# A change to a kernel

A Trainium2 kernel in Tile. Each change is traced through the code before it is run; then its result is given, and at the end why.

## The inputs

From the reference program:

~~~python
D_MODEL = 1024
BATCH = 1
SEQ = 512
DEPTH = 2
GRID_W = 64
CTX_LEN = 256
N_MIXERS = 2
N_RET_LAYERS = (DEPTH + 1) // 2
N_DIFF_LAYERS = DEPTH // 2
RET_HEADS = 4
RET_DK = D_MODEL // RET_HEADS
RET_DV = 2 * RET_DK
RET_CHUNK = 128
RET_IN = 2 * RET_HEADS * RET_DK + 3 * RET_HEADS * RET_DV
DIFF_HEADS = 8
DIFF_D = D_MODEL // (2 * DIFF_HEADS)
DIFF_Q_BLOCK = 128
FFN_HIDDEN = ((8 * D_MODEL // 3 + 127) // 128) * 128
CONV_W = 3
ROPE_BASE = 10000.0
EPS = 1e-6
kernel_name = "hybrid_retention_diffattn_dit"
_drawn_inputs = setup_inputs
def setup_inputs(seed: int = 0) -> dict:
    key = jax.random.key(seed)
    ks = jax.random.split(key, 24)
    f32 = jnp.float32
    nrm = lambda k, s, sc: jax.random.normal(k, s, f32) * sc
    base_logit = jnp.log(2.0 ** (5.0 + jnp.arange(RET_HEADS, dtype=f32)) - 1.0)
    return {
        "x": nrm(ks[0], (BATCH, SEQ, D_MODEL), 1.0),
        "c": nrm(ks[1], (BATCH, D_MODEL), 1.0),
        "ctx": nrm(ks[2], (BATCH, CTX_LEN, D_MODEL), 1.0),
        "c_ctx": nrm(ks[3], (D_MODEL,), 1.0),
        "ada_w": nrm(ks[4], (DEPTH, D_MODEL, 6 * D_MODEL), 0.5 * D_MODEL ** -0.5),
        "ada_b": nrm(ks[5], (DEPTH, 6 * D_MODEL), 0.02),
        "norm_g": 1.0 + nrm(ks[6], (DEPTH, 4, D_MODEL), 0.1),
        "ret_w_in": nrm(ks[7], (N_RET_LAYERS, D_MODEL, RET_IN), D_MODEL ** -0.5),
        "ret_w_out": nrm(ks[8], (N_RET_LAYERS, RET_HEADS * RET_DV, D_MODEL), (RET_HEADS * RET_DV) ** -0.5),
        "ret_decay_f": base_logit + nrm(ks[9], (N_RET_LAYERS, RET_HEADS), 0.05),
        "ret_decay_b": base_logit + nrm(ks[10], (N_RET_LAYERS, RET_HEADS), 0.05),
        "diff_w_in": nrm(ks[11], (N_DIFF_LAYERS, D_MODEL, 3 * D_MODEL), D_MODEL ** -0.5),
        "diff_w_out": nrm(ks[12], (N_DIFF_LAYERS, D_MODEL, D_MODEL), D_MODEL ** -0.5),
        "diff_lq1": nrm(ks[13], (N_DIFF_LAYERS, DIFF_D), 0.1),
        "diff_lk1": nrm(ks[14], (N_DIFF_LAYERS, DIFF_D), 0.1),
        "diff_lq2": nrm(ks[15], (N_DIFF_LAYERS, DIFF_D), 0.1),
        "diff_lk2": nrm(ks[16], (N_DIFF_LAYERS, DIFF_D), 0.1),
        "diff_subln": 1.0 + nrm(ks[17], (N_DIFF_LAYERS, 2 * DIFF_D), 0.1),
        "ffn_w_up": nrm(ks[18], (DEPTH, D_MODEL, 2 * FFN_HIDDEN), D_MODEL ** -0.5),
        "ffn_conv_w": nrm(ks[19], (DEPTH, CONV_W, FFN_HIDDEN), CONV_W ** -0.5),
        "ffn_conv_b": nrm(ks[20], (DEPTH, FFN_HIDDEN), 0.02),
        "ffn_w_down": nrm(ks[21], (DEPTH, FFN_HIDDEN, D_MODEL), FFN_HIDDEN ** -0.5),
    }
def setup_inputs(seed=0):
    import zlib
    import numpy as np
    out = dict(_drawn_inputs(seed))
    spreads = {}
    factors = {'diff_lq1': 4.972,
     'diff_lk1': 7.7,
     'diff_lq2': 4.893,
     'diff_lk2': 6.9,
     'ffn_conv_b': 7.842}
    for name, (base, spread) in spreads.items():
        noise = np.random.default_rng([zlib.crc32(name.encode()), seed]).standard_normal(out[name].shape)
        drawn = base * np.exp(spread * noise) if base else spread * noise
        out[name] = __import__('jax').numpy.asarray(drawn.astype(out[name].dtype))
    for name, factor in factors.items():
        out[name] = (out[name] * factor).astype(out[name].dtype)
    return out
~~~

## The kernel

This version passes the check below. Parts that the changes do not touch are left out, as marked.

~~~python
import math
from contextlib import ExitStack
import concourse.bass as bass
import concourse.tile as tile
from concourse import mybir
from concourse.masks import make_identity
from concourse._compat import with_exitstack
F32 = mybir.dt.float32
F32R = mybir.dt.float32r
BF16 = mybir.dt.bfloat16
AF = mybir.ActivationFunctionType
ALU = mybir.AluOpType
AX = mybir.AxisListType
PSUM = bass.MemoryType.PSUM
DRAM = bass.MemoryType.DRAM
P = 128
D = 1024
KT = 8
SEQ = 512
CTX = 256
NF = 22
EPS = 1e-6
AHEAD = 300
LAM_INIT = 0.8 - 0.6 * math.exp(-0.3)
@with_exitstack
def tile_hybrid_backbone(ctx: ExitStack, tc: tile.TileContext, A, out, dbg=None):
    nc = tc.nc
    ctx.enter_context(tc.manual_schedule(engines={mybir.EngineType.SP, mybir.EngineType.PE}))
    cst = ctx.enter_context(tc.tile_pool(name="cst", bufs=1))
    wp = ctx.enter_context(tc.tile_pool(name="wp", bufs=1))
    sp = ctx.enter_context(tc.tile_pool(name="sp", bufs=1))
    stp = ctx.enter_context(tc.tile_pool(name="stp", bufs=1))
    dr = ctx.enter_context(tc.tile_pool(name="dr", bufs=1, space=DRAM))
    def s2(dt=F32, shape=(P, 512), name="s2"):
        return sp.tile(list(shape), dt, tag="s2", name=name, bufs=31)
    def s6(dt=F32, shape=(P, 1536), name="s6"):
        return sp.tile(list(shape), dt, tag="s6", name=name, bufs=16)
    def t2(shape=(P, 512), dt=F32, name="t2"):
        return sp.tile(list(shape), dt, tag="t2", name=name, bufs=6)
# ... lines 40 to 46 left out
    def load_raw(src, big=False):
        raw = s6(name="wraw")[:, :1024] if big else wp.tile([P, 1024], F32, tag="wraw", name="wraw", bufs=3)
        nc.sync.dma_start(out=raw if len(src.shape) == 2 else raw.rearrange("p (a b) -> p a b", a=2), in_=src)
        return raw
    class W:
        def __init__(self, src, late=False, eng=None, big=False):
            raw = load_raw(src, big)
            with tc.high_priority(offset=AHEAD):
                self.make(raw, late, eng)
        def make(self, raw, late, eng):
            if late == "s6":
                self.n = 1024
                self.H, self.L = [s6(F32R, name="wlH")], [s6(F32R, name="wlL")]
                split(self.H[0][:, :1024], self.L[0][:, :1024], raw, eng)
            elif late:
                self.n = 512
                self.H = [s2(F32R, name="wlH") for _ in range(2)]
                self.L = [s2(F32R, name="wlL") for _ in range(2)]
                for i in range(2):
                    split(self.H[i], self.L[i], raw[:, i * 512 : i * 512 + 512], eng)
            else:
                self.n = 1024
                self.H = [wp.tile([P, 1024], F32R, tag="wH", name="wH", bufs=2)]
                self.L = [wp.tile([P, 1024], F32R, tag="wL", name="wL", bufs=2)]
                split(self.H[0], self.L[0], raw, eng)
        def __call__(self, c, n):
            i, o = divmod(c, self.n)
            return self.H[i][:, o : o + n], self.L[i][:, o : o + n]
    def mm3(ps, l, r, first, last):
        nc.tensor.matmul(ps, l[0], r[0], start=first, stop=False)
        nc.tensor.matmul(ps, l[0], r[1], start=False, stop=False)
        nc.tensor.matmul(ps, l[1], r[0], start=False, stop=last)
# ... lines 79 to 84 left out
    csil = cst.tile([P, KT, 2], F32, name="csil")
# ... lines 86 to 90 left out
    sel = cst.tile([4, 2], F32, name="sel")
    adab = cst.tile([P, 2, 6, KT], F32, name="adab")
    gn = cst.tile([P, 2, 4, KT], F32, name="gn")
    cw = cst.tile([P, 2, NF, 4], F32, name="cw")
# ... lines 95 to 112 left out
    h1d = dr.tile([768, D], F32, name="h1d")
# ... lines 114 to 135 left out
        if chunk in (1, 4):
            nc.vector.scalar_tensor_tensor(out=m, in0=m, scalar=1.0, in1=gn[:, layer, 0 if chunk == 1 else 2, :],
                                           op0=ALU.add, op1=ALU.mult)
        if chunk in (2, 5):
# ... lines 140 to 142 left out
        ps = psp.tile([P, 512], F32, tag="b", name="psg")
# ... lines 144 to 147 left out
    def load_gate(layer, chunk, v):
        i = layer * 4 + (0 if chunk == 2 else 2) + v
        g = [s2(name="G"), s2(name="G")]
        row = gd[i].rearrange("a b -> (a b)")
# ... lines 152 to 154 left out
    class UT:
# ... lines 156 to 161 left out
        def part(self, p, k):
            if p == "c" or isinstance(p, int) and p >= 4:
                a, n = (0, 256) if p == "c" else ((p - 4) * P, P)
                o = slice((k % 2) * 256 + a, (k % 2) * 256 + a + n)
                return self.slot(16 + k // 2)[:, o], self.slot(20 + k // 2)[:, o]
            o = slice(p * P, (p + 1) * P) if isinstance(p, int) else {
                "x": slice(0, 512), "g0": slice(0, 256), "g1": slice(256, 512)}[p]
            return self.slot(k)[:, o], self.slot(8 + k)[:, o]
# ... lines 170 to 182 left out
    def to_u(ps, n, k, u, p, layer, sub_i, v):
        H, L = u.part(p, k)
        uf = t2((P, n), name="uf")
        modulated(uf, ps, k, layer, sub_i, v)
        split(H, L, uf)
    def norm_pair(psp, u, p, xn, layer, sub_i, tag="b"):
# ... lines 189 to 197 left out
    def proj_tok(psp, u, units, toks, evac, first=None):
# ... lines 199 to 208 left out
    def feat(u, w, ps, p):
        for k in range(KT):
            mm3(ps, w(k * P, P), u.part(p, k), k == 0, k == KT - 1)
    def finish_a(ps, G, hp):
        r = rstd_of(ps[0], ps[1])
        tmp = []
        for i in range(2):
            tmp.append(t2(name="ft"))
            nc.vector.tensor_tensor(out=tmp[i], in0=ps[i], in1=G[i], op=ALU.mult)
        hn = [s2(name="hn"), s2(name="hn")]
        for i in range(2):
            nc.vector.scalar_tensor_tensor(out=hn[i], in0=tmp[i], scalar=r, in1=hp[i], op0=ALU.mult, op1=ALU.add)
# ... lines 221 to 224 left out
    class FFNUp:
        def __init__(self, psp, u, layer, withc, between):
            self.psp, self.u, self.layer, self.withc, self.between = psp, u, layer, withc, between
            self.hx, self.hc, self.w, self.ps = [], [], {}, {}
        def weights(self, f, gv, late):
            if (f, gv) not in self.w:
                self.w[f, gv] = W(A["up"][self.layer, 2 * f + gv], late)
            return self.w[f, gv]
        def run(self, f, gv, p, late=False):
            for _ in self.steps(f, gv, p, late):
                pass
        def steps(self, f, gv, p, late=False):
            w = self.weights(f, gv, late)
            key = (f, gv, "c" if p == "c" else "x")
            if key not in self.ps:
                self.ps[key] = self.psp.tile([P, 512], F32, tag="b", name="psf")
            o = {"x": slice(0, 512), "g0": slice(0, 256), "g1": slice(256, 512), "c": slice(0, 256)}[p]
            for k in range(KT):
                mm3(self.ps[key][:, o], w(k * P, P), self.u.part(p, k), k == 0, k == KT - 1)
                yield
        def conv(self, f, p):
            layer = self.layer
            if p == "x":
                if f % 3 == 0:
                    self.xt = s6(shape=(P, 3, 512), name="hTx")
                self.hx.append(self.xt[:, f % 3, :])
                dst, n = self.hx[f], 512
            else:
                if f % 2 == 0:
                    self.ct = s2(shape=(P, 2, 256), name="hTc")
                self.hc.append(self.ct[:, f % 2, :])
                dst, n = self.hc[f], 256
            g, v = self.ps.pop((f, 0, p)), self.ps.pop((f, 1, p))
            w0, w1, w2, cbias = (cw[:, layer, f, i : i + 1] for i in range(4))
            c = t2(name="conv")
            nc.scalar.activation(out=c[:, :n], in_=g[:, :n], func=AF.Identity, scale=w1, bias=cbias)
            nc.vector.scalar_tensor_tensor(out=c[:, 1:n], in0=g[:, : n - 1], scalar=w0, in1=c[:, 1:n],
                                           op0=ALU.mult, op1=ALU.add)
            nc.vector.scalar_tensor_tensor(out=c[:, : n - 1], in0=g[:, 1:n], scalar=w2, in1=c[:, : n - 1],
                                           op0=ALU.mult, op1=ALU.add)
            nc.scalar.activation(out=c[:, :n], in_=c[:, :n], func=AF.Silu)
            nc.vector.tensor_tensor(out=dst, in0=v[:, :n], in1=c[:, :n], op=ALU.mult)
        def rest(self, f0):
            parts = ("x", "c") if self.withc else ("x",)
            for f in range(f0, NF):
                for gv in range(2):
                    for p in parts:
                        self.run(f, gv, p)
                    self.between()
                for p in parts:
                    self.conv(f, p)
    def lhs_x(src):
        def at(k):
            x = src(k)
            H, L = s2(F32R, name="lxH"), s2(F32R, name="lxL")
            with tc.high_priority(offset=AHEAD):
                split(H, L, x)
            return lambda t: (H[:, t * P : (t + 1) * P], L[:, t * P : (t + 1) * P])
        return at
    def lhs_c(src):
        def at(k):
            x = src(k)
            HL = s2(F32R, (P, 2, 256), name="lcHL")
            with tc.high_priority(offset=AHEAD):
                split(HL[:, 0, :], HL[:, 1, :], x)
            return lambda t: (HL[:, 0, (t - 4) * P : (t - 3) * P], HL[:, 1, (t - 4) * P : (t - 3) * P])
        return at
    cbs = tc.tile_pool(name="cbs", bufs=1)
    cb = cbs.__enter__().tile([P, 2, 1024], F32, name="cb")
    l0 = tc.tile_pool(name="l0", bufs=1)
    l0p = l0.__enter__()
    psA = tc.tile_pool(name="psA", bufs=8, space=PSUM)
    psp = psA.__enter__()
    bank = lambda name, shape=(P, 512): psp.tile(list(shape), F32, tag="b", name=name)
# ... lines 299 to 320 stand in the diff
        nc.vector.tensor_scalar(out=adaF[:, 0, :, 1, k], in0=adaF[:, 0, :, 1, k], scalar1=1.0,
# ... lines 322 to 327 stand in the diff
        for i in range(2):
            nc.vector.tensor_scalar(out=hs[i], in0=hs[i], scalar1=r, scalar2=None, op0=ALU.mult)
    def xpose_x(k):
        ps = bank("pst")
        for t in range(4):
            nc.tensor.transpose(ps[:, t * P : (t + 1) * P], xs[t][k // 4][:, (k % 4) * P : (k % 4 + 1) * P], ident)
        return ps
    def warm(n):
        ps = bank("warm")
        for _ in range(n):
            nc.tensor.matmul(ps[:, :P], ones, ones, start=True, stop=True)
    warm(13)
    ada_w(0)
    xs = [load_h(tok_src(t)) for t in range(4)]
    for dst, src in ((sel, "sel"), (adab, "adab"), (gn, "gn")):
        nc.sync.dma_start(out=dst, in_=A[src])
# ... lines 344 to 377 stand in the diff
        scale_in(xs[t])
    gates = {}
    def silu_to(t, ps):
        gates[t] = s2(name="gate")
        nc.scalar.activation(out=gates[t], in_=ps, func=AF.Silu)
    for t in range(4):
        silu_to(t, gpx[t])
    def first_ctx():
        norm_pair(psp, U, "c", xs[4:6], 0, 0)
    def first_gate_ctx():
        for t in (4, 5):
            ps = bank("psa")
            for k in range(KT):
                mm3(ps, U.part(t, k), gw[k // 2]((k % 2) * 512, 512), k == 0, k == KT - 1)
            silu_to(t, ps)
    rcos = l0p.tile([P, 512], F32, name="rcos")
    rsin = l0p.tile([P, 512], F32, name="rsin")
    def constants():
        nc.sync.dma_start(out=cw, in_=A["cw"])
        nc.sync.dma_start(out=subg, in_=A["subln"])
        nc.scalar.activation(out=subg, in_=subg, func=AF.Copy, scale=1.0 - LAM_INIT)
        nc.sync.dma_start(out=rcos, in_=A["rope0"][0])
        nc.sync.dma_start(out=rsin, in_=A["rope0"][1])
        lq = t2((P, 256), name="lq")
        nc.sync.dma_start(out=lq, in_=A["lql"].rearrange("a b -> (a b)").partition_broadcast(P))
# ... lines 403 to 407 left out
        nc.vector.tensor_reduce(out=ls[:, 0:2], in_=lj[:, :128].rearrange("p (a b) -> p a b", a=2), axis=AX.X, op=ALU.add)
        nc.gpsimd.tensor_tensor(out=ls[:, 2:4], in0=etile[:, 0:2], in1=ls[:, 0:2], op=ALU.pow)
        nc.vector.tensor_tensor(out=ls[:, 4:5], in0=ls[:, 3:4], in1=ls[:, 2:3], op=ALU.subtract)
        nc.vector.tensor_scalar(out=nlam, in0=ls[:, 4:5], scalar1=-LAM_INIT, scalar2=None, op0=ALU.add)
        dec = st(name="dec")
        nc.sync.dma_start(out=dec, in_=A["decay"].partition_broadcast(P))
# ... lines 414 to 417 left out
        nc.vector.tensor_scalar(out=z2, in0=z, scalar1=2.0, scalar2=None, op0=ALU.add)
# ... lines 419 to 421 left out
        nc.vector.tensor_scalar(out=ac, in0=z2, scalar1=2.0 / 19, scalar2=2.0 / 17, op0=ALU.mult, op1=ALU.add)
        for n in range(15, 0, -2):
            nc.vector.tensor_tensor(out=ac, in0=ac, in1=z2, op=ALU.mult)
            nc.vector.tensor_scalar(out=ac, in0=ac, scalar1=2.0 / n, scalar2=None, op0=ALU.add)
        nc.vector.tensor_tensor(out=ac, in0=ac, in1=z, op=ALU.mult)
        nc.vector.scalar_tensor_tensor(out=ac, in0=nd, scalar=0.0, in1=ac, op0=ALU.max, op1=ALU.add)
        nc.vector.tensor_scalar(out=lg, in0=ac, scalar1=-1.0, scalar2=None, op0=ALU.mult)
        nc.sync.dma_start(out=cb, in_=A["cvec"].rearrange("a b -> (a b)").partition_broadcast(P))
        for v in range(2):
            nc.scalar.activation(out=cb[:, v, :], in_=cb[:, v, :], func=AF.Silu)
    ada_list = [(0, c, f, (0, 1)) for c in (2, 3, 4, 5) for f in range(KT)]
    ada_list += [(1, c, f, (0, 1) if c < 2 else (0,)) for c in range(6) for f in range(KT)]
    ada_at = [0]
    grows = []
    def ada_next(n=1):
        for _ in range(n):
            i = ada_at[0]
            if i >= len(ada_list):
                return
            ada_at[0] += 1
            layer, c, f, vecs = ada_list[i]
            ada_unit(cb, layer, c, f, vecs, i)
            if f == KT - 1:
                for v in vecs:
                    ada_finish(layer, c, v)
                    if c in (2, 5):
                        grows.append((layer, c, v))
# ... lines 449 to 451 left out
    def y_out(h, yg):
        for fp in range(2):
            ps = bank("psy", (P, 2, 256))
            for f in range(2):
                for t in range(2):
                    ff = 2 * fp + f
                    nc.tensor.transpose(ps[:, f, t * P : (t + 1) * P], yg[4 + t][:, ff * P : (ff + 1) * P], ident)
            o = t2((P, 2, 256), name="yo")
            nc.scalar.activation(out=o, in_=ps, func=AF.Copy)
            for f in range(2):
                nc.gpsimd.dma_start(out=yTd[h * 4 + 2 * fp + f, :, 512:768], in_=o[:, f, :])
        for f in range(4):
            ps = bank("psy")
            for t in range(4):
                nc.tensor.transpose(ps[:, t * P : (t + 1) * P], yg[t][:, f * P : (f + 1) * P], ident)
            o = t2(name="yo")
            nc.scalar.activation(out=o, in_=ps, func=AF.Copy)
            nc.gpsimd.dma_start(out=yTd[h * 4 + f, :, 0:512], in_=o)
    prev_y = None
    for h in range(4):
        w0 = h * 16
        qk = []
        for qi in range(2):
            px = [bank("psqx") for _ in range(2)]
            pc = bank("psqc", (P, 2, 256))
            for c in range(2):
# ... lines 478 to 486 left out
                if prev_y is not None and c == 0:
                    y_out(h - 1, prev_y)
                    prev_y = None
            hl = []
            for c in range(2):
# ... lines 492 to 495 left out
                H, L = s2(F32R, name="qxH"), s2(F32R, name="qxL")
# ... lines 497 to 506 left out
        for d in range(2):
            M = l0p.tile([P, 768], F32, tag=f"M{d}", name=f"M{d}")
            nc.sync.dma_start(out=M, in_=A["dtab"][d])
            nc.scalar.activation(out=M, in_=M, func=AF.Exp, scale=lg[:, 4 * d + h : 4 * d + h + 1])
# ... lines 511 to 516 left out
            Ms.append(M)
        if h > 0:
            gates = {}
            proj_tok(psp, U, [win[w0 + i] for i in range(4)], range(6), silu_to, gfirst)
# ... lines 521 to 523 left out
        if h == 0:
            gates = {}
            proj_tok(psp, U, [win[w0 + 12 + i] for i in range(4)], range(6), silu_to)
        pk = [[s6(F32R, name="PH"), s6(F32R, name="PL"), s6(F32R, name="PH"), s6(F32R, name="PL")] for _ in range(2)]
# ... lines 528 to 532 left out
        def put(d, key, ps, i0, n, m0):
            pi, o = offs[d][key]
            H, L = pk[d][2 * pi][:, o : o + n], pk[d][2 * pi + 1][:, o : o + n]
            tmp = t2(name="ptmp")
            nc.vector.scalar_tensor_tensor(out=tmp[:, :n], in0=ps[:, i0 : i0 + n], scalar=1.0 / 16.0,
                                           in1=Ms[d][:, m0 : m0 + n], op0=ALU.mult, op1=ALU.mult)
            split(H, L, tmp[:, :n])
            blk[d][key] = (H, L, i0)
        for j in range(6):
            ps = bank("pss")
            js = slice((j % 4) * P, (j % 4 + 1) * P)
            kk = [(kx[c][0][:, js], kx[c][1][:, js]) if j < 4 else (kcH[:, c, js], kcL[:, c, js]) for c in range(2)]
            for c in range(2):
                mm3(ps, kk[c], qx[c], c == 0, c == 1)
            if j < 4:
                put(0, ("x", j), ps, P * j, 512 - P * j, 0)
                put(1, ("x", j), ps, 0, P * j + P, 640 - P * j)
                continue
            c_ = j - 4
            psc = bank("pssc")
            for c in range(2):
                mm3(psc[:, :256], kk[c], (qcH[:, c, :], qcL[:, c, :]), c == 0, c == 1)
# ... lines 555 to 559 left out
        def split_v(t, ps):
            H, L = s2(F32R, name="vH"), s2(F32R, name="vL")
            nc.scalar.activation(out=H, in_=ps, func=AF.Copy)
            sub(L, ps, H.bitcast(F32))
            V[t] = (H, L)
        proj_tok(psp, U, [win[w0 + 8 + i] for i in range(4)], (4, 5, 0, 1, 2, 3), split_v)
        def retain(d, i, gate):
# ... lines 567 to 573 left out
            ps = bank("pso")
            for n, (key, j) in enumerate(terms):
                H, L, i0 = blk[d][key]
                o = ii * P - i0
                mm3(ps, (H[:, o : o + P], L[:, o : o + P]), V[j], n == 0, n == len(terms) - 1)
# ... lines 579 to 581 left out
            rsq(s[:, 1:2], s[:, 0:1], 512, 1)
            nc.vector.scalar_tensor_tensor(out=gate, in0=ps, scalar=s[:, 1:2], in1=gate, op0=ALU.mult, op1=ALU.mult)
        for i in (4, 5, 0, 1, 2, 3):
            retain(0, i, yg[i])
        if h > 0:
            gates = {}
            proj_tok(psp, U, [win[w0 + 12 + i] for i in range(4)], range(6), silu_to)
        for i in (4, 5, 3, 2, 1, 0):
            retain(1, i, gates[i])
            nc.vector.tensor_tensor(out=yg[i], in0=yg[i], in1=gates[i], op=ALU.add)
        prev_y = yg
    def load_y(src, lo, hi):
        def at(k):
            y = s2(name="yin")
            nc.sync.dma_start(out=y[:, : hi - lo], in_=src[k, :, lo:hi])
# ... lines 597 to 609 stand in the diff
                    if t == 3:
                        hook()
                    pss[t] = [bank("pso") for _ in range(2)]
                run(t, k, w, lt)
            if k >= nk - 6:
                hp.append(load_h(prev(len(hp))))
        last = [(k, W(unit(k), "s6" if k == nk - 1 else False), lx(k)) for k in (nk - 2, nk - 1)]
        Gc = load_gate(0, chunk, 1)
        wcs, lcs = [], {}
        def ahead(k):
            for j in range(min(k + 3, nk - 1) + 1):
                if j not in lcs:
                    lcs[j] = lc(j)
                if j == len(wcs) and j <= k + 2:
                    wcs.append(W(unit(j), j % 3 == 2 if seven else "s6" if j % 2 == 0 else False))
        ahead(0)
        for t in range(4):
            for k, w, lt in last:
                run(t, k, w, lt)
        u = Seven() if seven else UT()
        hs, xn = {}, {}
        def fin(t):
            hs[t] = finish_a(pss[t], G, hp[t])
        def sc(t):
            xn[t] = scaled(hs[t], t < 4)
        def tr(g):
            norm_pair(psp, u, f"g{g}", [xn[2 * g], xn[2 * g + 1]], layer, sub_i)
        fin(0)
        fin(1)
        def keep(t):
            store(dst_x(t), hs[t])
# ... lines 641 to 646 stand in the diff
            side[8] = lambda: tr(1)
        for t in (4, 5):
            pss[t] = [bank("pso") for _ in range(2)]
        first = None
        for k in range(nk):
            ahead(k)
            if k in side:
# ... lines 654 to 660 stand in the diff
        for t in (4, 5):
            hs[t] = finish_a(pss[t], Gc, hp[t])
        for t in (4, 5):
            sc(t)
        def ctx_part():
            if dst_c is not None:
                for t in (4, 5):
                    store(dst_c(t), hs[t])
            if seven:
                u.ctx_part(xn)
# ... lines 671 to 677 stand in the diff
        def tiles(self):
            if not self.H:
                for i in ORDER:
                    self.H[i], self.L[i] = s6(F32R, (P, 4, 384), name="tH"), s6(F32R, (P, 4, 384), name="tL")
        def sums(self, lo1, hi1, lo2, hi2, T, at):
            a, b, c, d = T
            stt = nc.vector.scalar_tensor_tensor
            sub(a, lo1, hi1)
# ... lines 686 to 692 stand in the diff
            uf = []
            for k in (q, q + 4):
                ps = bank("pst")
                for t in range(4):
                    nc.tensor.transpose(ps[:, t * P : (t + 1) * P], xn[t][k // 4][:, (k % 4) * P : (k % 4 + 1) * P], ident)
                uf.append(t2((P, 2, 2, P), name="uf"))
                modulated_on(uf[-1].rearrange("p a b c -> p (a b c)"), ps, k, 0, k < 4)
            v = [x[:, :, i, :] for x in uf for i in range(2)]
            T = [t2((P, 2, 2, P), name="T") for _ in range(2)]
# ... lines 702 to 708 stand in the diff
                    k = q + 4 * i
                    for j in range(2):
                        nc.tensor.transpose(ps[:, i, j * P : (j + 1) * P],
                                            xn[4 + j][k // 4][:, (k % 4) * P : (k % 4 + 1) * P], ident)
                for i in range(2):
                    modulated_on(uf[i][:, q, :], ps[:, i, :], q + 4 * i, 1, i == 0)
            v = [x[:, :, i * P : (i + 1) * P] for x in uf for i in range(2)]
            T = [t2((P, 4, P), name="T") for _ in range(4)]
            self.sums(*v, T, lambda o: o[:, :, 256:384])
        def at(self, i, k, p):
            o = {"x": slice(0, 256), "c": slice(256, 384), "all": slice(0, 384)}[p]
            return self.H[i][:, k, o], self.L[i][:, k, o]
    def modulated_on(uf, ps, k, v, act):
        a, b = adaF[:, 0, v, 4, k : k + 1], adaF[:, 0, v, 3, k : k + 1]
        if act:
# ... lines 724 to 830 stand in the diff
        return [W(din[i], True) for i in (2, 3)]
    u, ctx_part, first = sublayer_out(
        NF, down, hx, lhs_c(load_y(hd, 512, 768)), 5, lambda t: rows(h1d, t),
        lambda t: rows(h2d, t), None, 1, 0, lambda: flush_rows(psp), pre_in, begun=begun)
    if dbg is not None:
        nc.gpsimd.dma_start(out=dbg["h1"], in_=h1d)
        nc.gpsimd.dma_start(out=dbg["h2"], in_=h2d)
    U = u
    lo, hi = slice(0, 64), slice(64, 128)
    cbs.__exit__(None, None, None)
    l1 = tc.tile_pool(name="l1", bufs=1, reuse_waits="tile")
    l1p = l1.__enter__()
    x2 = lambda name, shape=(P, 512): l1p.tile(list(shape), F32R, tag="x2", name=name, bufs=7)
    dcos = l1p.tile([P, 512], F32, name="dcos")
    dsin = l1p.tile([P, 512], F32, name="dsin")
    nc.gpsimd.dma_start(out=dcos, in_=A["rope1"][0])
    nc.gpsimd.dma_start(out=dsin, in_=A["rope1"][1])
    def rope(ps, eng=None, add=None):
        r, s = t2(name="dr"), t2(name="ds")
        nc.vector.stream_shuffle(s, ps, mask=[(i + 16) % 32 for i in range(32)])
        nc.vector.tensor_tensor(out=r, in0=ps, in1=dcos, op=ALU.mult)
        (eng or nc.vector).tensor_tensor(out=s, in0=s, in1=dsin, op=ALU.mult)
        (add or nc.vector).tensor_tensor(out=r, in0=r, in1=s, op=ALU.add)
# ... lines 854 to 856 left out
    def q_split(o, px, eng=None, add=None):
        q = rope(px, eng, add)
        o.q1, o.q2 = x2("q1"), x2("q2")
        for dst, h_, l_ in ((o.q1, lo, hi), (o.q2, hi, lo)):
            nc.scalar.activation(out=dst[h_, :], in_=q[h_, :], func=AF.Copy, scale=0.125)
            nc.vector.scalar_tensor_tensor(out=dst[l_, :], in0=q[h_, :], scalar=0.125, in1=dst[h_, :].bitcast(F32),
                                           op0=ALU.mult, op1=ALU.subtract)
    def k_split(o, px, eng=None, add=None):
        kr = rope(px, eng, add)
        o.k1, o.k2 = s2(F32R, name="k1"), s2(F32R, name="k2")
        o.l1, o.l2 = s2(F32R, name="kl1"), s2(F32R, name="kl2")
        for dst, ldst, a in ((o.k1, o.l1, lo), (o.k2, o.l2, hi)):
            for b in (lo, hi):
                nc.scalar.activation(out=dst[b, :], in_=kr[a, :], func=AF.Copy)
            for b in (lo, hi):
                sub(ldst[b, :], kr[a, :], dst[a, :].bitcast(F32))
    def kc_split(o, pc):
        o.kc, o.klc = s2(F32R, (P, 2, 256), name="kc"), x2("klc", (P, 2, 256))
        for i, a in ((0, lo), (1, hi)):
            for b in (lo, hi):
                nc.scalar.activation(out=o.kc[b, i, :], in_=pc[a, :256], func=AF.Copy)
        for i, a, b in ((0, lo, lo), (0, lo, hi), (1, hi, lo), (1, hi, hi)):
            sub(o.klc[b, i, :], pc[a, :256], o.kc[a, i, :].bitcast(F32))
    q0x, k0x = bank("psq"), bank("psk")
    qks = {0: QK()}
    feat(U, first[0], q0x, "x")
    q_split(qks[0], q0x)
    feat(U, first[1], k0x, "x")
    ctx_part()
    k_split(qks[0], k0x)
    v0 = [bank("psv", (P, 2, 256)) for _ in range(3)]
    wv = [W(din[i]) for i in range(2)]
    def v_tiles(ps, wv, tp):
        for k in range(KT):
            w = wv[k // 4]((k % 4) * 256, 256)
            for j in range(2):
                mm3(ps[:, j, :], U.part(2 * tp + j, k), w, k == 0 and j == 0, k == KT - 1 and j == 1)
                yield
    def v_split(ps):
        H, L = s2(F32R, (P, 2, 256), name="dvH"), s2(F32R, (P, 2, 256), name="dvL")
        nc.scalar.activation(out=H, in_=ps, func=AF.Copy)
        sub(L, ps, H.bitcast(F32))
        return H, L
    vs = {0: []}
    k0c = bank("pskc")
    for tp in range(2):
        for _ in v_tiles(v0[tp], wv, tp):
            pass
        vs[0].append(v_split(v0[tp]))
    feat(U, first[1], k0c[:, :256], "c")
    kc_split(qks[0], k0c)
    for _ in v_tiles(v0[2], wv, 2):
        pass
    vs[0].append(v_split(v0[2]))
    psA.__exit__(None, None, None)
    psB = tc.tile_pool(name="psB", bufs=1, space=PSUM, reuse_waits="tile")
    psp = psB.__enter__()
    NB = {"b": 2, "pt": 2, "po": 1, "s3": 1}
    class Banks:
        def tile(self, shape, dt, tag, name):
            return psp.tile(list(shape), dt, tag=tag, name=name, bufs=NB[tag])
    pb = Banks()
    bt = lambda tag, name, shape=(P, 512): pb.tile(shape, F32, tag, name)
# ... lines 920 to 929 left out
        ps = bt("b", "psq")
# ... lines 931 to 935 left out
        ps = bt("b", "psk")
# ... lines 937 to 939 left out
        ps = bt("b", "pskc")
# ... lines 941 to 968 left out
    up = lambda i: A["up"][1, i]
# ... lines 970 to 984 left out
    def part(outs, then=None):
        g = outs[0][0] // 2
        for kp in range(3):
            w = nextw()
            for kk in range(2):
                k = 2 * kp + kk
                while k >= 4 and k not in yT:
                    yield
                lt = lt_of(g, k)
                if k + 3 < 4:
                    lt_of(g, k + 3)
                if then is not None:
                    lt_of(then, k)
                if kp == 2:
                    continue
                for t, ps in outs:
                    mm3(ps, lt(t), w(kk * 512, 512), k == 0, k == 5)
                    yield
                    yield
        for t, ps in outs:
            for kk in range(2):
                mm3(ps, lt_of(g, 4 + kk)(t), w(kk * 512, 512), False, kk == 1)
                yield
                yield
    acc, acct = {}, {}
# ... lines 1010 to 1012 left out
        acc[t, n] = acct[t][:, n, :]
        with tc.high_priority(offset=20):
# ... lines 1015 to 1025 left out
        for hd in range(1, 8):
# ... lines 1027 to 1037 left out
        for tiles, n, then in (((0, 1), 0, None), ((0, 1), 1, 1), ((2, 3), 1, None)):
# ... lines 1039 to 1052 left out
        for i, _ in enumerate(part(outs)):
# ... lines 1054 to 1061 left out
        for t, ps in outs:
# ... lines 1063 to 1065 left out
        with tc.high_priority(offset=300):
# ... lines 1067 to 1071 left out
    held = [0]
    slot = [0]
    def fill(n):
        for _ in range(n):
# ... lines 1076 to 1080 left out
    class Head:
# ... lines 1082 to 1084 left out
        def scores(self, qt):
# ... lines 1086 to 1100 left out
            for a in range(2):
                acc = self.sums[:, qt : qt + 1] if a == 0 else nm[:, 2:3]
                nc.scalar.activation(out=E[:, a, :], in_=S[:, a * 768 : a * 768 + 768], func=AF.Exp,
                                     bias=nm[:, a : a + 1], accum_out=acc)
# ... lines 1105 to 1170 left out
    early = [(f, gv) for f in range(3) for gv in range(2)]
# ... lines 1172 to 1175 left out
        def tile(self, shape, dt, tag, name):
            i, self.n = self.n, self.n + 1
            if i < 3 or i >= 6 and i % 6 in (2, 3):
                j = i if i < 3 else i % 6 - 2
                if j == 0:
                    self.s3 = bt("s3", name, (P, 1536))
                return self.s3[:, j * 512 : (j + 1) * 512]
            return bt("po" if i == 3 else "b" if i % 6 in (4, 5) else "pt", name)
    F = FFNUp(Rotation(), u1, 1, False, lambda: None)
# ... lines 1185 to 1190 left out
    for s in range(32 + 4):
        slot[0] = s
        if s < 32:
            hd, qt = seq[s]
# ... lines 1195 to 1213 left out
        if 1 <= s <= 32:
            hd, qt = seq[s - 1]
            heads[hd].xpose(qt)
        fill(n2)
        if s % 2 == 1 and 3 <= s <= 33:
            hd, qt = seq[s - 2]
# ... lines 1220 to 1223 left out
    for _ in fl:
# ... lines 1225 to 1228 left out
        for _ in tile_end(t, w, pss):
# ... lines 1230 to 1249 left out
    lx = lhs_x(lambda k: F.hx[k])
# ... lines 1251 to 1274 left out
def _layout(inp):
# ... lines 1276 to 1320 left out
    cw = np.concatenate([a["ffn_conv_w"], a["ffn_conv_b"][:, None]], axis=1)
# ... lines 1322 to 1325 left out
    row, col = (t // 64).astype(f), (t % 64).astype(f)
# ... lines 1327 to 1356 left out
~~~

## The check

Each version is built for the chip and then run in the instruction-level simulator with its race detector on. The run must end, and the outputs must be finite and agree with the reference within bounds. A version can fail by a data race, a semaphore race, a deadlock, NaN or inf, wrong values, a read of memory that it has not written, or a refusal by the build. The simulator fills memory that was never written with NaN and refuses most reads of bytes that still belong to an earlier tile. Tile gives a tile its slot at its first write; tiles of one tag take their slots in the order in which the code first writes them, while other ready work may be reordered; a deadlock over slots is found when the kernel is built.

## Change 1, to the kernel above

~~~diff
--- before.py
+++ after.py
@@ -299,22 +299,29 @@
     U = UT()
     win = A["ret_in"]
     wada = {}
+    RAW = (0, 1)
     def ada_mm(k):
         ps = bank("psada")
+        n = 2 if k in RAW else 4
         for kh in range(2):
             w = wada.pop((k, kh))
             for q in range(4):
+                first, last = kh == 0 and q == 0, kh == 1 and q == 3
+                if k in RAW:
+                    nc.tensor.matmul(ps[:2, :256], csil[:, kh * 4 + q, :], w[:, q * 256 : q * 256 + 256], start=first, stop=last)
+                    continue
                 H, L = w(q * 256, 256)
                 c = cs[:, kh * 4 + q, :]
-                nc.tensor.matmul(ps[:4, :256], c, H, start=kh == 0 and q == 0, stop=False)
-                nc.tensor.matmul(ps[:4, :256], c, L, start=False, stop=kh == 1 and q == 3)
+                nc.tensor.matmul(ps[:4, :256], c, H, start=first, stop=False)
+                nc.tensor.matmul(ps[:4, :256], c, L, start=False, stop=last)
         row = t2((P, 256), name="adarow")
-        nc.scalar.activation(out=row[:4, :], in_=ps[:4, :256], func=AF.Copy)
+        nc.scalar.activation(out=row[:n, :], in_=ps[:n, :256], func=AF.Copy)
         return row
     def ada_fin(k, row):
         pf = bank("psadaf")
         for s in range(2):
-            nc.tensor.matmul(pf[:, 2 * s : 2 * s + 2], row[:4, s * P : (s + 1) * P], sel, start=True, stop=True)
+            n = 2 if k in RAW else 4
+            nc.tensor.matmul(pf[:, 2 * s : 2 * s + 2], row[:n, s * P : (s + 1) * P], sel[:n, :], start=True, stop=True)
         for s in range(2):
             nc.vector.tensor_scalar(out=adaF[:, 0, :, s, k], in0=pf[:, 2 * s : 2 * s + 2],
                                     scalar1=adab[:, 0, s, k : k + 1], scalar2=None, op0=ALU.add)
@@ -322,6 +329,9 @@
                                 scalar2=gn[:, 0, 0, k : k + 1], op0=ALU.add, op1=ALU.mult)
     def ada_w(k):
         for kh in range(2):
+            if k in RAW:
+                wada[k, kh] = load_raw(A["ada0"][k * 2 + kh], True)
+                continue
             wada[k, kh] = W(A["ada0"][k * 2 + kh], late=("s6" if kh == 0 else True) if k % 2 == 1 else False, eng=nc.gpsimd if 2 * k + kh in (5, 9, 13, 4, 6, 0) else None, big=True)
     def scale_in(hs):
         r = rstd_of(hs[0], hs[1])
@@ -344,34 +354,35 @@
     for t in range(4):
         scale_in(xs[t])
     rows_, gw = {}, {}
-    def u_of(k):
+    def u_of(k, between=lambda: None):
         ps = xpose_x(k)
+        between()
         ada_fin(k, rows_.pop(k))
         to_u(ps, 512, k, U, "x", 0, 0, 0)
     rows_[0] = ada_mm(0)
-    warm(6)
     ada_w(1)
     gw[0] = W(win[0], late=True)
+    warm(2)
     u_of(0)
-    warm(8)
+    ada_w(2)
     rows_[1] = ada_mm(1)
-    warm(4)
-    ada_w(2)
-    u_of(1)
-    warm(4)
-    rows_[2] = ada_mm(2)
     gpx = [bank("psa") for _ in range(4)]
+    def gate_x(k, t):
+        mm3(gpx[t], U.part(t, k), gw[k // 2]((k % 2) * 512, 512), k == 0, k == KT - 1)
     for k in range(KT):
         if k % 2 == 1 and k < 7:
             gw[k // 2 + 1] = W(win[k // 2 + 1], late=True)
         if k + 3 < KT:
             ada_w(k + 3)
+        if k + 1 < KT:
+            u_of(k + 1, lambda: (gate_x(k, 0), gate_x(k, 1)))
+        else:
+            gate_x(k, 0)
+            gate_x(k, 1)
+        gate_x(k, 2)
+        gate_x(k, 3)
         if k + 2 < KT:
-            u_of(k + 2)
-        if k + 3 < KT:
-            rows_[k + 3] = ada_mm(k + 3)
-        for t in range(4):
-            mm3(gpx[t], U.part(t, k), gw[k // 2]((k % 2) * 512, 512), k == 0, k == KT - 1)
+            rows_[k + 2] = ada_mm(k + 2)
     qw = [W(win[4])]
     xs += [load_h(tok_src(t)) for t in (4, 5)]
     for t in (4, 5):
@@ -597,13 +608,15 @@
             return y[:, : hi - lo]
         return at
     rows = lambda a, t: a[t * P : (t + 1) * P, :]
-    def sublayer_out(nk, unit, lx, lc, chunk, prev, dst_x, dst_c, layer, sub_i, hook, pre, seven=False, begun=()):
+    def sublayer_out(nk, unit, lx, lc, chunk, prev, dst_x, dst_c, layer, sub_i, hook, pre, seven=False, early=None, begun=()):
         G = load_gate(0, chunk, 0)
         pss, hp = {}, []
         def run(t, k, w, lt):
             for n in range(2):
                 mm3(pss[t][n], lt(t), w(n * 512, 512), k == 0, k == nk - 1)
         for k in range(nk - 2):
+            if seven:
+                ada_next(2)
             w, lt = begun[k] if k < len(begun) else (W(unit(k)), lx(k))
             for t in range(4):
                 if k == 0:
@@ -641,6 +654,7 @@
         side = {0: lambda: fin(2), 1: lambda: fin(3), 2: lambda: (keep(0), sc(0)), 3: lambda: (keep(1), sc(1)),
                 4: lambda: (keep(2), sc(2)), 5: lambda: (keep(3), sc(3))}
         if seven:
+            side[13] = early
             side |= {6 + 2 * q: lambda q=q: u.x_part(q, xn) for q in range(4)}
         else:
             side[5] = lambda: (keep(3), sc(3), tr(0))
@@ -654,7 +668,7 @@
                 side[k]()
             if k == nk - 2:
                 hp = {t: load_h(prev(t)) for t in (4, 5)}
-            if k == nk - 1:
+            if k == nk - (2 if seven else 1):
                 first = pre()
             for t in (4, 5):
                 run(t, k, wcs[k], lcs[k])
@@ -671,7 +685,7 @@
             else:
                 norm_pair(psp, u, "c", [xn[4], xn[5]], layer, sub_i)
         return u, ctx_part, first
-    ORDER = (1, 6, 5, 7, 2, 3, 4)
+    ORDER = (1, 6, 7, 5, 2, 4, 3)
     class Seven:
         def __init__(self):
             self.H, self.L = {}, {}
@@ -686,7 +700,7 @@
             sub(b, hi2, hi1)
             stt(out=c, in0=hi2, scalar=-1.0, in1=a, op0=ALU.mult, op1=ALU.subtract)
             stt(out=d, in0=c, scalar=-1.0, in1=lo2, op0=ALU.mult, op1=ALU.subtract)
-            for i, x in ((1, lo1), (6, c), (5, a), (7, b), (2, lo2), (3, hi2), (4, d)):
+            for i, x in ((1, lo1), (6, c), (7, b), (5, a), (2, lo2), (4, d), (3, hi2)):
                 split(at(self.H[i]), at(self.L[i]), x)
         def x_part(self, q, xn):
             self.tiles()
@@ -702,7 +716,7 @@
             self.sums(*v, [x[:, i] for x in T for i in range(2)],
                       lambda o: o[:, q, :256].rearrange("p (a c) -> p a c", a=2))
         def ctx_part(self, xn):
-            uf = [s6(shape=(P, 4, 256), name="ufc") for _ in range(2)]
+            uf = [wp.tile([P, 1024], F32, tag="wraw", name="ufc", bufs=3).rearrange("p (a b) -> p a b", a=4) for _ in range(2)]
             for q in range(4):
                 ps = bank("pst", (P, 2, 256))
                 for i in range(2):
@@ -724,107 +738,116 @@
             nc.scalar.activation(out=uf, in_=ps, func=AF.Identity, scale=a, bias=b)
         else:
             nc.vector.tensor_scalar(out=uf, in0=ps, scalar1=a, scalar2=b, op0=ALU.mult, op1=ALU.add)
-    hd = dr.tile([NF, P, 768], F32, name="hd")
-    nop = [0]
-    def seven_w(f):
+    def seven_load(f):
         up = A["up"][0]
-        g = load_raw(up[2 * f])
-        sa, sb = s6(name="sa")[:, :1024], s6(name="sb")[:, :1024]
+        sa = s6(name="sa")[:, :1024]
         v2 = s2(name="v2")
         nc.sync.dma_start(out=sa.rearrange("p (u c) -> p u c", u=2),
                           in_=up[2 * f : 2 * f + 2, :, :512].rearrange("u p c -> p u c"))
-        nc.sync.dma_start(out=sb, in_=up[2 * f])
+        g = load_raw(up[2 * f])
         nc.sync.dma_start(out=v2, in_=up[2 * f + 1, :, 512:])
         with tc.high_priority(offset=AHEAD):
-            acc = lambda o, x: nc.gpsimd.dma_start(out=o, in_=x, accum_op=ALU.add)
-            acc(sa, up[2 * f + 1])
-            acc(sb[:, 512:], up[2 * f, :, :512])
-            for i in range(2):
-                acc(sb[:, i * 512 : i * 512 + 512], sa[:, 512:])
-            ops = {}
+            nc.gpsimd.dma_start(out=sa, in_=up[2 * f + 1], accum_op=ALU.add)
+        return g, sa, v2
+    def seven_w(loaded):
+        g, sa, v2 = loaded
+        with tc.high_priority(offset=AHEAD):
             H, L = wp.tile([P, 1024], F32R, tag="wH", name="wH", bufs=2), wp.tile([P, 1024], F32R, tag="wL", name="wL", bufs=2)
             split(H, L, g)
-            ops[1], ops[2] = (H[:, :512], L[:, :512]), (H[:, 512:], L[:, 512:])
-            for i, x in ((6, sb[:, :512]), (5, sa[:, 512:]), (7, sa[:, :512]), (3, sb[:, 512:]), (4, v2)):
+            ops = {1: (H[:, :512], L[:, :512]), 2: (H[:, 512:], L[:, 512:])}
+            sb = [s2(name="sb") for _ in range(2)]
+            nc.vector.tensor_tensor(out=sb[0], in0=g[:, :512], in1=sa[:, 512:], op=ALU.add)
+            for i, x in ((6, sb[0]), (7, sa[:, :512]), (5, sa[:, 512:]), (4, v2), (3, sb[1])):
+                if i == 3:
+                    nc.vector.tensor_tensor(out=sb[1], in0=g[:, 512:], in1=sb[0], op=ALU.add)
                 H, L = s2(F32R, name="opH"), s2(F32R, name="opL")
                 split(H, L, x)
                 ops[i] = H, L
         return ops
-    def ffn0(u, ops, ctx_part, then):
-        pool = tc.tile_pool(name="ff", bufs=1)
-        fp = pool.__enter__()
+    def seven_pass(f, u, ops, p, fp, after):
+        o, n = {"x": (0, 256), "c": (256, 128), "all": (0, 384)}[p]
+        o = slice(o, o + n)
         wide = lambda name: fp.tile([P, 3, 2, P], F32, tag=name, name=name)
-        for f in range(NF):
-            banks = {}
-            nxt = []
-            def product(i, p):
-                if i not in banks:
-                    banks[i] = bank("psf")
-                o = {"x": slice(0, 256), "c": slice(256, 384), "all": slice(0, 384)}[p]
-                H, L = ops[i]
-                for k in range(4):
-                    s = slice(k * P, k * P + P)
-                    mm3(banks[i][:, o], (H[:, s], L[:, s]), u.at(i, k, p), k == 0 and p != "c", k == 3 and p != "x")
-            def three(x):
-                return x[:, :384].rearrange("p (a c) -> p a c", a=3)
-            tmp = lambda name: s2(shape=(P, 384), name=name)
-            if f == 0:
-                for i in ORDER[:4]:
-                    product(i, "x")
-                ctx_part()
-                for i in ORDER[:4]:
-                    product(i, "c")
-            for i in ORDER:
-                if f > 0 or i in ORDER[4:]:
-                    product(i, "all")
-                ps = banks[i][:, :384]
-                add = lambda o, a, b: nc.vector.tensor_tensor(out=o, in0=a, in1=b, op=ALU.add)
-                if i == 1:
-                    nxt.append(seven_w(f + 1) if f + 1 < NF else then())
-                    p1 = tmp("p1")
-                    nc.scalar.activation(out=p1, in_=ps, func=AF.Copy)
-                elif i == 6:
-                    u2 = tmp("u2")
-                    add(u2, ps, p1)
-                elif i == 5:
-                    p5, u4 = tmp("p5"), tmp("u4")
-                    nc.scalar.activation(out=p5, in_=ps, func=AF.Copy)
-                    add(u4, u2, p5)
-                elif i == 7:
-                    u3, v = tmp("u3"), wide("val")
-                    add(u3, ps, u2)
-                    add(v[:, :, 1, :], three(u3), three(p5))
-                elif i == 2:
-                    g = wide("gate3")
-                    add(g[:, :, 0, :], three(ps), three(p1))
-                elif i == 3:
-                    add(g[:, :, 1, :], three(ps), three(u4))
-                else:
-                    add(v[:, :, 0, :], three(ps), three(u3))
-            flat = lambda x: x.rearrange("p a b c -> p (a b c)")
-            g, v = flat(g), flat(v)
-            c = flat(wide("conv3"))
-            w0, w1, w2, cbias = (cw[:, 0, f, i : i + 1] for i in range(4))
-            nc.scalar.activation(out=c, in_=g, func=AF.Identity, scale=w1, bias=cbias)
-            for a, b in ((0, 512), (512, 768)):
+        part = lambda x: x[:, {"x": slice(0, 2), "c": slice(2, 3), "all": slice(0, 3)}[p]]
+        tmp = lambda name: s2(shape=(P, n), name=name)
+        three = lambda x: x.rearrange("p (a c) -> p a c", c=P)
+        add = lambda o, a, b: nc.vector.tensor_tensor(out=o, in0=a, in1=b, op=ALU.add)
+        banks = {}
+        for i in ORDER:
+            on = {2: 1, 3: 5, 4: 7}.get(i)
+            banks[i] = banks[on] if on else bank("psf")[:, o]
+            ps = banks[i]
+            H, L = ops[i]
+            for k in range(4):
+                l, r = (H[:, k * P : k * P + P], L[:, k * P : k * P + P]), u.at(i, k, p)
+                for j, (a, b) in enumerate(((l[0], r[0]), (l[0], r[1]), (l[1], r[0]))):
+                    nc.tensor.matmul(ps, a, b, start=on is None and k == 0 and j == 0, stop=k == 3 and j == 2,
+                                     skip_group_check=on is not None)
+            if i == 1:
+                after()
+                p1 = tmp("p1")
+                nc.scalar.activation(out=p1, in_=ps, func=AF.Copy)
+            elif i == 6:
+                u2 = tmp("u2")
+                add(u2, ps, p1)
+            elif i == 7:
+                u3 = tmp("u3")
+                add(u3, ps, u2)
+            elif i == 5:
+                v = wide("val")
+                add(part(v)[:, :, 1, :], three(ps), three(u3))
+            elif i == 2:
+                g = wide("gate3")
+                nc.scalar.activation(out=part(g)[:, :, 0, :], in_=three(ps), func=AF.Copy)
+            elif i == 4:
+                add(part(v)[:, :, 0, :], three(ps), three(u2))
+            else:
+                add(part(g)[:, :, 1, :], three(ps), three(u2))
+        flat = lambda x: x.rearrange("p a b c -> p (a b c)")
+        g, v, c = flat(g), flat(v), flat(wide("conv3"))
+        w0, w1, w2, cbias = (cw[:, 0, f, i : i + 1] for i in range(4))
+        s = {"x": slice(0, 512), "c": slice(512, 768), "all": slice(0, 768)}[p]
+        nc.scalar.activation(out=c[:, s], in_=g[:, s], func=AF.Identity, scale=w1, bias=cbias)
+        for a, b in ((0, 512), (512, 768)):
+            if s.start <= a and b <= s.stop:
                 nc.vector.scalar_tensor_tensor(out=c[:, a + 1 : b], in0=g[:, a : b - 1], scalar=w0, in1=c[:, a + 1 : b],
                                                op0=ALU.mult, op1=ALU.add)
                 nc.vector.scalar_tensor_tensor(out=c[:, a : b - 1], in0=g[:, a + 1 : b], scalar=w2, in1=c[:, a : b - 1],
                                                op0=ALU.mult, op1=ALU.add)
-            nc.scalar.activation(out=c, in_=c, func=AF.Silu)
-            nc.vector.scalar_tensor_tensor(out=v, in0=v, scalar=-1.0, in1=c, op0=ALU.mult, op1=ALU.mult)
-            nc.gpsimd.dma_start(out=hd[f], in_=v)
-            ada_next(1)
-            ops = nxt[0]
+        nc.scalar.activation(out=c[:, s], in_=c[:, s], func=AF.Silu)
+        nc.vector.scalar_tensor_tensor(out=c[:, s], in0=v[:, s], scalar=-1.0, in1=c[:, s], op0=ALU.mult, op1=ALU.mult)
+        nc.gpsimd.dma_start(out=hd[f, :, s], in_=c[:, s])
+    def ffn0(u, loads, ops, ctx_part, then):
+        pool = tc.tile_pool(name="ff", bufs=1)
+        fp = pool.__enter__()
+        end = []
+        def more(f):
+            if f < NF:
+                loads.append(seven_load(f))
+        def prepare(f):
+            if f < NF:
+                ops.append(seven_w(loads[f]))
+            else:
+                end.extend(then())
+        seven_pass(0, u, ops[0], "x", fp, lambda: prepare(1))
+        seven_pass(1, u, ops[1], "x", fp, lambda: more(2))
+        ctx_part()
+        seven_pass(0, u, ops[0], "c", fp, lambda: None)
+        seven_pass(1, u, ops[1], "c", fp, lambda: (prepare(2), more(3)))
+        for f in range(2, NF):
+            seven_pass(f, u, ops[f], "all", fp, lambda: (prepare(f + 1), more(f + 2)))
         pool.__exit__(None, None, None)
-        return ops
+        return end
+    hd = dr.tile([NF, P, 768], F32, name="hd")
+    loads = []
     u, ctx_part, first = sublayer_out(
         16, lambda k: A["ret_out"][k], lhs_x(load_y(yTd, 0, 512)), lhs_c(load_y(yTd, 512, 768)), 2, tok_src,
-        lambda t: rows(h1d, t), lambda t: rows(h1d, t), 0, 1, lambda: y_out(3, prev_y), lambda: seven_w(0), True)
+        lambda t: rows(h1d, t), lambda t: rows(h1d, t), 0, 1, lambda: y_out(3, prev_y), lambda: seven_w(loads[0]), True,
+        lambda: loads.extend(seven_load(f) for f in range(2)))
     flush_rows(psp)
     l0.__exit__(None, None, None)
     down, hx = lambda k: A["down"][0, k], lhs_x(load_y(hd, 0, 512))
-    begun = ffn0(u, first, ctx_part, lambda: [(W(down(0)), hx(0)), (W(down(1), True), hx(1))])
+    begun = ffn0(u, loads, [first], ctx_part, lambda: [(W(down(0)), hx(0)), (W(down(1), True), hx(1))])
     ada_next(len(ada_list))
     din = A["diff_in"]
     def pre_in():
~~~

### Trace

1. Hunks in order.
 - `ada_mm`/`ada_fin`/`ada_w`: chunks k=0,1 use unsplit F32 weights (tag `s6`) against `csil`, with 2 PSUM rows and `sel[:2]`.
 - Start-up loop: `u_of(k+1)` is interleaved with `gate_x`, and `ada_mm` runs two ahead.
 - `sublayer_out`: gains `ada_next(2)` per k, `side[13] = early`, and `pre()` at k=14 when `seven`.
 - `ORDER` and `sums`: new order 1,6,7,5,2,4,3.
 - `ctx_part`: `ufc` moves from `s6` to `wraw`.
 - `seven_load`/`seven_w`: replace the old `seven_w`; `sb` becomes two `s2` tiles.
 - `seven_pass`/`ffn0`: four banks per pass, three of them continued; f=0,1 run "x" and then "c".

2. RAW path. `load_raw(..., True)` yields `s6[:, :1024]`, F32. The matmul has lhsT `csil[:, kh*4+q, :]` as [128,2], rhs [128,256] and output `ps[:2, :256]`: eight matmuls with start at kh=0,q=0 and stop at kh=1,q=3. Both operands are F32, so the types agree. Rows 0..1 are copied and only `row[:2]` is read, so no unwritten row is touched. Does `sel[:2, :]` form the identity? This holds if `cs` stores both high parts and then both low parts; those lines and the contents of `sel` are left out. The shape is consistent with it. This remains a small unseen dependency.

3. Start-up loop by hand. Before it: `rows_[0]`, `ada_w(1)`, `gw[0]`, `u_of(0)`, `ada_w(2)`, `rows_[1]`.
 - k=0: `ada_w(3)`; `u_of(1)` pops `rows_[1]`, with gates (0,0),(0,1) between; then gates (0,2),(0,3); then `ada_mm(2)` pops `wada[2,*]`, which is loaded.
 - k=3: `gw[2]`, `ada_w(6)`, `u_of(4)` with `rows_[4]` made at k=2, then `ada_mm(5)`.
 - k=7: only the four gates.

 Each `U.part(t,k)` is written an iteration before its gate. The lambda is called at once, so its `k` is current.

4. Slots there. For `wH` (2): chunk 2 takes both and they are freed by `ada_mm(2)` at the end of k=0; chunk 4 takes them at k=1. For `s2` at k=5: at most 8 for xs if each load is a pair, 16 for `gw` and 4 for chunk 7 give at most 28 of 31. Banks: 4 `gpx` plus `pst`, `psadaf` and `psada` make 7 of 8. No cycle appears.

5. Could `ada_next(2)` in the x loop need a ninth bank while eight `pso` banks are live? `ada_unit` and `ada_finish` are called without `psp`, whereas `flush_rows(psp)` receives it. The printed `psg` line uses `psp`, which fits `flush_rows`. The bodies are left out, so this rests on the call signatures. There are 14 trips, hence at most 28 units; `ada_next` returns when the list ends, and the later `ada_next(len(ada_list))` takes the rest, if any.

6. Weights algebra. After its accumulating DMA, `sa` holds up0[:512]+up1[:512] and up1[:512]+up1[512:]. The old `sb` halves were g0+sa1 and g0+g1+sa1. The new `sb[0]` = g0+sa1 and `sb[1]` = g1+`sb[0]`, which are equal. `sa` reads follow the DMA by Tile's dependency tracking.

7. Product algebra. Old results: gate0=p1+p2, gate1=p1+p6+p5+p3, val1=p1+p6+p7+p5, val0=p1+p6+p7+p4. New results:
 - bank 1 ends as p1+p2, copied to gate0;
 - `u2`=p6+p1 and `u3`=p7+u2;
 - val1=p5+u3;
 - bank 7 is p7+p4, so val0 adds `u2`;
 - bank 5 is p5+p3, so gate1 adds `u2`.

 All four match. `sums` feeds the same expressions to the same indices.

8. Continued accumulation. Bank 1 is opened by product 1 with start, read by ScalarE into `p1`, then product 2 adds with start false. The Trainium skill's PSUM page says that bits stay set until a `first_mm` over that bank and that a synchronised mid-group read is allowed. Each `psf` is its own bank, so products 6, 7 and 5 cannot clear bank 1. The read-before-write order comes from Tile's bank tracking. "c" passes open fresh banks with their own start, so columns 256:384 are never accumulated unopened. `skip_group_check` covers the reopened groups.

9. Partial passes. For "x", n=256, `part(v)[:, :, 1, :]` is [128,2,128] and matches `three(ps)`; conv covers columns 0:512. For "c", n=128 and the slice is a=2, columns 512:768. `c[:, s]`, `g[:, s]` and `v[:, s]` contain only written columns, and the conv condition picks exactly the matching span. "x" reads `u.at` 0:256 before `ctx_part` writes 256:384; the "c" passes follow it. `hd` gets all 768 columns for f=0,1.

10. List indices. `early` appends loads 0 and 1; `pre` uses `loads[0]`. Pass 0 x makes ops[1]; pass 1 x loads 2; pass 1 c makes ops[2] and loads 3; f=2 makes ops[3] and loads 4; f=21 calls `then()`, whose two pairs fill `end`. `side[13]` collides with none of 0..5, 6, 8, 10, 12.

11. `s6`: Seven holds 14; `sa` 0 and 1 make 16, exactly full. The `"s6"` weight of `last` was consumed in the x phase. `sa2` is requested in pass 1 x, after seven_w(0) and seven_w(1) released theirs; `ufc` no longer needs the tag. `wraw` (3): g0 and g1 are gone by then; g2 and two `ufc` make three, and g3 comes after.

12. `wH`: chunk 15's weight takes 12's slot and ops[0] takes 13's, which PE frees at k=13, before `pre()` at k=14 needs it. ops[1] takes 15's. ops[2] waits for ops[0], whose last use is pass 0 c, earlier on PE than pass 1 c product 1.

13. `s2`, tightest at pass 1 x: 10+10 operand tiles, `v2` of f=2, and ctx `hs` and `xn` at most 8 if each is a fresh pair: 29. Adding `p1` and `u2` gives 31. `u3` would be the 32nd, but `p1` has no reader after `u2`, so its slot returns and the count stays 31. In pass 0 x, `sb[1]` is written after product 4's split freed `v2`, keeping it below 31. In `all` passes: 20+2+2+3=27. No wait on a later instruction arises.

14. Forecast. No fault was found. The riskiest new accesses are the continued banks, closed by `start=on is None and ...` with one bank per opened product, and the tight `s2` count, closed by `p1` ending at `u2`. The unseen layout of `sel` and the unseen ada helpers leave some doubt. The version is expected to pass.

Verdict before the run: it passes the check (chance of passing: 79 in 100).

### Result

The version passed the check. It also gave the right result on a Trainium2 chip.

## Why change 1 passed

A near version deadlocked:

~~~text
DeadlockException: Deadlock detected!
Tile wH_7818 (needed by I-7820, InstActivation from kernel.py::45) is waiting for a slot of tag 'wH' (without tag= or offset=, a tile's tag is its name) of pool 'wp' (bufs=2); all of that tag's slots are held by wH_7275, wH_7406.
Tile ufc_7647 (needed by I-7654, InstTensorScalarPtr from kernel.py::740) is waiting for a slot of tag 's6' of pool 'sp' (bufs=16); all of that tag's slots are held by sa_7541, tH_6927, tH_6929, tH_6931, tH_6933, tH_6935, tH_6937, tH_6939, tL_6928, tL_6930, tL_6932, tL_6934, tL_6936, tL_6938, tL_6940, ufc_7646.
[cut]
~~~

From that version to this one:

~~~diff
--- before.py
+++ after.py
@@ -717,5 +717,5 @@
                       lambda o: o[:, q, :256].rearrange("p (a c) -> p a c", a=2))
         def ctx_part(self, xn):
-            uf = [s6(shape=(P, 4, 256), name="ufc") for _ in range(2)]
+            uf = [wp.tile([P, 1024], F32, tag="wraw", name="ufc", bufs=3).rearrange("p (a b) -> p a b", a=4) for _ in range(2)]
             for q in range(4):
                 ps = bank("pst", (P, 2, 256))
@@ -739,6 +739,4 @@
         else:
             nc.vector.tensor_scalar(out=uf, in0=ps, scalar1=a, scalar2=b, op0=ALU.mult, op1=ALU.add)
-    hd = dr.tile([NF, P, 768], F32, name="hd")
-    nop = [0]
     def seven_load(f):
         up = A["up"][0]
~~~

The easiest place to break was `ctx_part`, which runs between the "x" and "c" passes of f=0 and f=1. The seven-product operands hold 14 `s6` slots of 16. Pass 1 "x" calls `more(2)`, so one more `sa` is already written. That leaves one slot, and `ctx_part` needs two `ufc` tiles at once.

The near version took them from `s6`. Its message lists exactly this: 14 `tH`/`tL`, `sa_7541` and `ufc_7646`, with `ufc_7647` waiting. `sa_7541`, likely that of f=2, is released only by `seven_w(loads[2])`. That call is `prepare(2)` in pass 1 "c". Its split of `g` needs a `wH` slot, and its reads of `sa` write `s2` tiles, which come after `p1` of pass 0 "c" in that tag's order. `wH_7818` waits on `wH_7275` and `wH_7406`, likely the operands of f=0 and f=1. Their last readers are "c" products, and that `p1` copies one; these products read what `ctx_part` writes, so the circle closes.

The line `wp.tile([P, 1024], F32, tag="wraw", name="ufc", bufs=3)` breaks it. At that point only the `g` of f=2 holds `wraw`, since those of f=0 and f=1 were released by their last reads in `seven_w`, the adds into `sb[1]`. One plus two is three, and the `g` of f=3 is written later. The rule, from message and code: a tile must not wait for a slot whose release depends on that tile. The removed early `hd` and `nop` lines have no part in it.

The trace in hindsight. Step 11 decided it: 14 operand tiles plus `sa`, with `ufc` moved to `wraw`, where "g2 and two `ufc` make three". Step 12 gives the `wH` order, one of the two waits in the message, though the trace never followed the circle that the near version met.



Steps 2, 4, 5 and 13 leaned on left-out lines: the layout of `cs` and `sel`, whether `load_h` gives pairs, the pool used by `ada_unit`, and how many tiles `scaled` makes. The pass shows that these did no harm under the check, and the chip result was right as well; it does not confirm the exact counts of 28 and 31.

To carry over. When a change loads the next iteration's tiles before a step that also allocates from that tag, count the live slots at that step and check that no release it waits for depends on the step itself.
